# A change to a kernel

A Trainium2 kernel in Tile for eight cores. Each change is traced through the code before it is run; then its result is given, and at the end why.

## The inputs

From the reference program:

~~~python
D_MODEL = 2048
BATCH = 1
SEQ = 256
DEPTH = 1
CHUNK = 64
Q_BLOCK = 128
ROPE_THETA = 10000.0
EPS = 1e-6
DA_HEADS = 8
DA_HEAD_DIM = 128
DA_V_DIM = 2 * DA_HEAD_DIM
DA_QK_WIDTH = DA_HEADS * 2 * DA_HEAD_DIM
DA_WIDTH = DA_HEADS * DA_V_DIM
RW_HEAD_DIM = 64
RW_HEADS = D_MODEL // RW_HEAD_DIM
RW_WIDTH = RW_HEADS * RW_HEAD_DIM
RW_DECAY_RANK = max(32, int(round(math.sqrt(D_MODEL) * 1.8 / 32)) * 32)
RW_AAA_RANK = max(32, int(round(math.sqrt(D_MODEL) * 1.8 / 32)) * 32)
RW_GATE_RANK = max(32, int(round(0.6 * D_MODEL ** 0.8 / 32)) * 32)
RW_GN_EPS = 1e-5 * RW_HEAD_DIM
RW_TOTAL = 3 * RW_WIDTH + RW_DECAY_RANK + RW_AAA_RANK + RW_GATE_RANK
D_FF = -(-8 * D_MODEL // (3 * 256)) * 256
OFF_DA_Q = 0
OFF_DA_K = OFF_DA_Q + DA_QK_WIDTH
OFF_DA_V = OFF_DA_K + DA_QK_WIDTH
OFF_RW = OFF_DA_V + DA_WIDTH
OFF_GATE = OFF_RW + RW_TOTAL
N_IN = OFF_GATE + 2 * D_MODEL
kernel_name = "hybrid_diffattn_rwkv7_gated_block"
~~~

The reference program's inputs, by name, type and shape, before any split over the cores:

~~~text
x: bfloat16 [1, 256, 2048]
w_in: bfloat16 [1, 2048, 16832]
b_gate: bfloat16 [1, 4096]
g_mix_pre: bfloat16 [1, 2048]
g_mix_post: bfloat16 [1, 2048]
g_ffn_pre: bfloat16 [1, 2048]
g_ffn_post: bfloat16 [1, 2048]
da_lambda_q: bfloat16 [1, 2, 128]
da_lambda_k: bfloat16 [1, 2, 128]
da_subln_g: bfloat16 [1, 256]
rw_mu: bfloat16 [1, 6592]
rw_w0: bfloat16 [1, 2048]
rw_w_up: bfloat16 [1, 96, 2048]
rw_a0: bfloat16 [1, 2048]
rw_a_up: bfloat16 [1, 96, 2048]
rw_g_up: bfloat16 [1, 256, 2048]
rw_k_k: bfloat16 [1, 2048]
rw_k_a: bfloat16 [1, 2048]
rw_r_k: bfloat16 [1, 32, 64]
rw_ln_w: bfloat16 [1, 2048]
rw_ln_b: bfloat16 [1, 2048]
w_branch_a: bfloat16 [1, 2048, 2048]
w_branch_b: bfloat16 [1, 2048, 2048]
w_out: bfloat16 [1, 2048, 2048]
w_ffn_in: bfloat16 [1, 2048, 11264]
w_ffn_out: bfloat16 [1, 5632, 2048]
~~~

## The kernel

This version passes the check below. Parts that the changes do not touch are left out, as marked.

~~~python
import math
import numpy as np
import ml_dtypes
import concourse.bass as bass
from concourse import mybir
from contextlib import ExitStack
ACT = mybir.ActivationFunctionType
ALU = mybir.AluOpType
AX = mybir.AxisListType
BF = mybir.dt.bfloat16
F32 = mybir.dt.float32
ALL8 = ("core_a", "core_b", "hbm")
def input_shard_spec():
    c3 = (None, None, ALL8)
    c2 = (None, ALL8)
    return {
        "w_branch_a": c3, "w_branch_b": c3, "w_out": (None, ALL8, None), "w_ffn_out": c3,
        "rw_w_up": c3, "rw_a_up": c3, "rw_g_up": c3,
        "rw_w0": c2, "rw_a0": c2, "rw_k_k": c2, "rw_k_a": c2,
        "rw_r_k": (None, ALL8, None), "rw_ln_w": c2, "rw_ln_b": c2,
        "g_ffn_post": c2,
    }
# ... lines 23 to 47 left out
    data = np.concatenate([a.astype(np.float32) for _, a in parts], 1).astype(ml_dtypes.bfloat16)
    return data, offs
def kernel(tc, ins, outs):
    nc = tc.nc
    V, S, G, PE, SY = nc.vector, nc.scalar, nc.gpsimd, nc.tensor, nc.sync
    out = outs[0]
    mm = PE.matmul
    P = 128
    with tc.sbuf_pool(name="cst", bufs=1) as cp, \
# ... lines 57 to 61 left out
        def acc_tile(name):
            return pacc.tile([P, 2, 256], F32, name=name, tag="acc")
        def rw_tile(name, shape=(P, 512), dt=F32):
            return prw.tile(list(shape), dt, name=name, tag="rw")
        def at_tile(name, shape=(P, 512), dt=F32):
            return pat.tile(list(shape), dt, name=name, tag="at")
# ... lines 68 to 72 left out
        xt = p1.tile([P, 2, 2048], BF, name="xt", tag="big")
        LOW = ap.tile([P, 8, 256], BF, name="LOW", tag="LOW")
        cont = ap.tile([P, 4096], BF, name="cont", tag="cont")
# ... lines 76 to 79 left out
        OA = ap.tile([P, 2, 8, 256], BF, name="OA", tag="OA")
        NW = 8
        def wtile(name):
            return wp.tile([P, 16, 256], BF, name=name, tag="w", bufs=NW)
        data, offs = _consts()
        cst_d = nc.inline_tensor(data, name="cst_tab")
        cst = cp.tile([P, data.shape[1]], BF, name="cst")
        def C(n):
            o, w = offs[n]
            return cst[:, o:o + w]
        pra = p1.tile([16, 128], BF, name="pra")
        prm = p1.tile([P, 128], BF, name="prm")
        prm2 = p1.tile([36, 128], BF, name="prm2")
        pT2 = cp.tile([P, 36], F32, name="pT2")
        onesb = cp.tile([P, 128], BF, name="onesb")
# ... lines 95 to 105 left out
        W = ins["w_in"][0].rearrange("(k p) c -> p k c", p=P)
        wlow = ap.tile([P, 16, 128], BF, name="wlow", tag="wl")
        for i in range(2):
            SY.dma_start(out=wlow[:, i * 8:i * 8 + 8, :], in_=W[:, i * 8:i * 8 + 8, bass.ds(pid * 56 + 12288, 128)])
        def load_w_dyn(name, off, pieces=2):
            t = wtile(name)
            n = 16 // pieces
            for i in range(pieces):
                SY.dma_start(out=t[:, i * n:(i + 1) * n, :],
                             in_=W[:, i * n:(i + 1) * n, bass.ds(pid * 256 + off, 256)])
            return t
        def vrow(r, apv, n):
            G.dma_start(out=prm[r:r + n, :], in_=apv.rearrange("(r c) -> r c", c=128))
# ... lines 119 to 142 left out
        onesf = cp.tile([P, 128], F32, name="onesf")
        V.memset(onesf[:], 1.0)
        kcon = cp.tile([P, 4], F32, name="kcon")
# ... lines 146 to 149 left out
        mhalf = cp.tile([P, 16], F32, name="mhalf")
# ... lines 151 to 153 left out
        if True:
            sem_i = [0]
            def bcast(dst, src, pattern, acquire):
                s = cc.sems[sem_i[0]]
                sem_i[0] += 1
                inc = cc.remote_dma_broadcast_einops(dst, src, remote_sem=s, repeat=pattern)
                cc.wait_inc(s, inc, acquire=[acquire])
            man = ExitStack()
            man.enter_context(tc.manual_schedule(engines={mybir.EngineType.PE, mybir.EngineType.Activation, mybir.EngineType.DVE}))
            xg = p1.tile([P, 16, 256], BF, name="xg", tag="xg")
            gmT = cp.tile([P, 16], F32, name="gmT")
            S.preload_act_table_set("natural_log_exp_and_others")
            warm = at_tile("warm")
            def spin(n):
                for _ in range(n):
                    mm(warm[:, 0:128], onesb[:], onesb[:], start=True, stop=True)
            spin(22)
            pT = cp.tile([P, 128], F32, name="pT")
            def pv(j):
                return pT[:, j:j + 1]
            ss = cp.tile([P, 2], F32, name="ss")
            ss4 = cp.tile([P, 2, 4], F32, name="ss4")
            rstd = cp.tile([P, 2], F32, name="rstd")
            tsrc = {}
            KB = (0, 1, 2, 3)
            KO = [kb * 4 + i for kb in KB for i in range(4)]
# ... lines 180 to 182 left out
            for i, kb in enumerate(KB):
# ... lines 184 to 189 left out
                for t in range(2):
                    junk = p1.tile([P, 1024], BF, name="junk", tag="junk")
                    S.activation(junk[:, 0:512], xt[:, t, kb * 512:(kb + 1) * 512], ACT.Square, accum_out=ss4[:, t, i:i + 1])
            for i, k in enumerate(KO):
                if i < 15:
                    V.tensor_scalar(xg[:, k, :], tsrc[k], gmT[:, k:k + 1], None, ALU.mult)
                else:
                    S.activation(xg[:, k, :], tsrc[k], ACT.Copy, scale=gmT[:, k:k + 1])
            V.tensor_reduce(ss[:], ss4[:], AX.X, ALU.add)
            S.activation(rstd[:], ss[:], ACT.Ln, scale=1.0 / 2048, bias=kcon[:, 1:2])
            S.activation(rstd[:], rstd[:], ACT.Exp, scale=-0.5)
            S.preload_act_table_set("exp_and_others")
            spin(10)
            dg = cp.tile([P, 2, 128], F32, name="dg", tag="dg")
            def proj(ps, w, c0, lo=0, hi=16):
                for i in range(lo, hi):
                    k = KO[i]
                    mm(ps, w[:, k, c0:c0 + 128], xg[:, k, :], start=i == 0, stop=i == 15)
            lps = at_tile("lps", (P, 256))
            proj(lps[:], wlow, 0, 0, 8)
            spin(6)
            proj(lps[:], wlow, 0, 8, 16)
            for t in range(2):
                V.tensor_scalar(dg[:, t, :], eye, rstd[:, t:t + 1], None, ALU.mult)
# ... lines 214 to 216 left out
            dp = cp.tile([P, 32], F32, name="dp")
            V.tensor_scalar(dp[:, 0:6], pT[:, 48:54], -1.0, 1.0, ALU.mult, ALU.add)
            V.tensor_scalar(dp[:, 6:7], pT[:, 72:73], -1.0, 1.0, ALU.mult, ALU.add)
            rps = at_tile("rps", (P, 256))
            mm(rps[:], onesf[:], dg[:].rearrange("p a b -> p (a b)"), start=True, stop=True)
            rbc = cp.tile([P, 256], F32, name="rbc")
            V.tensor_copy(rbc[:], rps[:])
            def dv(j):
                return dp[:, j:j + 1]
            def shift_mix(dst, ps, mu, om, n=P, pm=None):
                pb = tp.tile([P, 258], BF, name="pb", bufs=3)
                pm = pm or tp.tile([P, 256], BF, name="pm", bufs=3)
                G.memset(pb[:, 1:2], 0.0)
                V.tensor_tensor(pb[:, 2:258], ps, rbc[:], ALU.mult)
                V.tensor_scalar(pm[:], pb[:, 1:257], mu, None, ALU.mult)
                V.scalar_tensor_tensor(dst, pb[0:n, 2:258], om[0:n], pm[0:n, :], ALU.mult, ALU.add)
            lowx = ap.tile([64, 256], BF, name="lowx")
            shift_mix(lowx[:], lps[:], pv(72), dv(6), 64, cp.tile([P, 256], BF, name="pml", tag="gpost"))
            bcast(LOW[0:64], lowx[:], "R p f -> S p R f", LOW[:])
            gpost = cp.tile([P, 256], BF, name="gpost", tag="gpost")
            SY.dma_start(out=gpost[:], in_=ins["g_ffn_post"][0:1].broadcast_to([P, 256]))
            wr = load_w_dyn("wr", 6144)
            wv = load_w_dyn("wv", 10240)
            SY.dma_start(out=cst[:, 768:], in_=cst_d[:, 768:])
            lam_t = p1a.tile([P, 4, 128], BF, name="lam_t")
            SY.dma_start(out=lam_t[:, 0:2, :], in_=ins["da_lambda_q"][0:1].broadcast_to([P, 2, 128]))
            SY.dma_start(out=lam_t[:, 2:4, :], in_=ins["da_lambda_k"][0:1].broadcast_to([P, 2, 128]))
            SY.dma_start(out=gup[24:56, 0, :], in_=gu[0:32, :])
            SY.dma_start(out=gup[0:56, 1:5, :], in_=gu[32:256, :].rearrange("(s p) c -> p s c", p=56))
            wq = load_w_dyn("wq", 0)
            wkk = load_w_dyn("wkk", 2048)
            xow = ap.tile([32, 2048], BF, name="xow", tag="wl")
# ... lines 249 to 253 left out
            def load_w_st(name, src):
                t = wtile(name)
                sv = src.rearrange("(k p) c -> p k c", p=P)
                for i in range(2):
                    SY.dma_start(out=t[:, i * 8:(i + 1) * 8, :], in_=sv[:, i * 8:(i + 1) * 8, :])
                return t
            wba = load_w_st("wba", ins["w_branch_a"][0])
            wbb = load_w_st("wbb", ins["w_branch_b"][0])
            wo_t = wtile("wo")
            wo = wo_t[:].rearrange("p a b -> p (a b)").rearrange("p (k c) -> p k c", k=2)
            wov = ins["w_out"][0].rearrange("(k p) c -> p k c", p=P)
            for i in range(2):
                SY.dma_start(out=wo[:, :, i * 1024:(i + 1) * 1024], in_=wov[:, :, i * 1024:(i + 1) * 1024])
            FI = ins["w_ffn_in"][0].rearrange("(k p) c -> p k c", p=P)
# ... lines 268 to 278 left out
            V.tensor_scalar(dp[:, 12:14], pT[:, 60:62], 0.5, None, ALU.mult)
            V.tensor_scalar(dp[:, 14:16], pT[:, 60:62], -0.5, 1.0, ALU.mult, ALU.add)
            V.tensor_scalar(dp[:, 20:22], pT[:, 75:77], 0.8, None, ALU.mult)
            rx = p1.tile([P, 2, 256], BF, name="rx")
            kx = p1.tile([P, 2, 256], BF, name="kx")
            vx = p1.tile([P, 2, 256], BF, name="vx")
            thl = p1a.tile([P, 2, 256], BF, name="thl")
            kk = p1a.tile([P, 512], BF, name="kk", tag="kk")
            sq = p1.tile([P, 512], BF, name="sq", tag="sq")
# ... lines 288 to 296 left out
            thw = p1a.tile([P, 512], F32, name="thw", tag="thw")
            tha = p1a.tile([P, 512], BF, name="tha", tag="tha")
# ... lines 299 to 318 left out
            nn = p1.tile([P, 512], F32, name="nn", tag="nn")
# ... lines 320 to 323 left out
            L = p1a.tile([P, 512], F32, name="L", tag="L")
# ... lines 325 to 327 left out
            rn = p1a.tile([P, 512], BF, name="rn", tag="rn")
            Gp = p1.tile([P, 512], BF, name="Gp", tag="Gp")
            Gm = p1.tile([P, 512], BF, name="Gm")
            Gx = p1.tile([P, 512], BF, name="Gx", tag="Gx")
            GC = cp.tile([P, 8], F32, name="GC")
# ... lines 333 to 338 left out
            pr = p1.tile([P, 1024], BF, name="pr", tag="junk")[:, 0:516].rearrange("p (a b) -> p a b", a=2)
            def evac_r(f, a):
                G.memset(pr[:, f, 1:2], 0.0)
                V.tensor_tensor(pr[:, f, 2:258], a[:, 0, :], rbc[:], ALU.mult)
            Kz = p1.tile([P, 2, 512], BF, name="Kz")
            Bz = p1.tile([P, 2, 512], BF, name="Bz")
            G.memset(Bz[:], 0.0)
            G.memset(Kz[:], 0.0)
            an = p1a.tile([P, 512], BF, name="an")
            G.tensor_scalar(an[:], tha[:], -0.5, -0.5, ALU.mult, ALU.add)
            ak = p1a.tile([P, 512], BF, name="ak")
# ... lines 350 to 357 left out
            AR = p1.tile([P, 4, 2, 128], BF, name="AR")
            def v4(t):
                return t[:].rearrange("p (a b) -> p a b", b=128)
# ... lines 361 to 365 left out
            for p in range(2):
                sl = slice(64 * p, 64 * p + 64)
                kz_ = V.tensor_tensor(Kz[sl, p, :], kp[sl, :], Gm[sl, :], ALU.mult)
            mask_us = C("ups").unsqueeze(1).broadcast_to([P, 4, 128])
            mask_ui = C("upi").unsqueeze(1).broadcast_to([P, 4, 128])
            mask_lo = C("lo").unsqueeze(1).broadcast_to([P, 4, 128])
            mask_bd = C("bd").unsqueeze(1).broadcast_to([P, 2, 128])
            ABK = p1.tile([P, 8, 4, 128], BF, name="ABK", tag="big")
            ABs, AKs, ABr, AKr = ([ABK[:, 2 * j + T] for T in range(2)] for j in range(4))
            Wc = p1.tile([P, 2, 4, 64], BF, name="Wc", tag="Gp")
            Uu = p1.tile([P, 2, 4, 64], BF, name="Uu", tag="Gx")
            Vz = p1.tile([P, 2, 2, 2, 128], BF, name="Vz")
            G.memset(Vz[:], 0.0)
            Khz = p1.tile([P, 2, 2, 2, 128], BF, name="Khz")
            Bhz = p1.tile([P, 2, 2, 2, 128], BF, name="Bhz")
            G.memset(Khz[:], 0.0)
            G.memset(Bhz[:], 0.0)
            Vu = p1.tile([P, 2, 2, 128], BF, name="Vu")
            Z01 = [tp.tile([P, 4, 128], BF, name=f"Z{T}") for T in range(2)]
            scale = 128 ** -0.5
            cr = p1.tile([P, 256], BF, name="cr")
            sr = p1.tile([P, 256], BF, name="sr")
            vt = p1.tile([P, 2, 256], BF, name="vt")
            ros = [p1.tile([P, 2, 256], BF, name=f"ro{i}") for i in range(2)]
            qr, kr = ros
            gate = [ap.tile([P, 2, 256], BF, name=f"gate{i}") for i in range(2)]
            late = []
            def gate_act():
                while late:
                    dst, gp = late.pop(0)
                    S.activation(gp[:], gp[:], ACT.Exp, scale=-1.0)
                    S.activation(gp[:], gp[:], ACT.Ln, bias=onesf[:, 0:1])
                    S.activation(dst, gp[:], ACT.Exp, scale=-1.0)
            def fillgen():
                for i, w in enumerate((wq, wkk)):
                    a = acc_tile(f"qk{i}")
                    for f in range(2):
                        for k in range(16):
                            mm(a[:, f, :], w[:, k, f * 128:(f + 1) * 128], xg[:, k, :], start=k == 0, stop=k == 15)
                            if k < 15 or f == 0:
                                yield
                    if i == 0:
                        with tc.issue_after((kz_).ins):
                            V.tensor_tensor(cr[:], C("cos"), rbc[:], ALU.mult)
                            V.tensor_tensor(sr[:], C("sin"), rbc[:], ALU.mult)
                    ro = ros[i]
                    rb = tp.tile([P, 2, 256], BF, name="rb", bufs=1)
                    qb = tp.tile([P, 2, 256], BF, name="qb", bufs=1)
# ... lines 414 to 416 left out
                    V.tensor_tensor(rb[64:128], qb[0:64], sr[0:64].unsqueeze(1).broadcast_to([64, 2, 256]), ALU.mult)
                    V.tensor_tensor(ro[:], ro[:], rb[:], ALU.add)
                    yield
                for t in range(2):
                    a = acc_tile(f"vv{t}")
                    for k in range(16):
                        mm(a[:, 0, :], xg[:, k, t * 128:(t + 1) * 128], wvv[:, k, :], start=k == 0, stop=k == 15)
# ... lines 424 to 427 left out
                for i, w in enumerate((wga, wgb)):
                    for f in range(2):
                        a = acc_tile(f"g{i}{f}")
                        for k in range(16):
                            mm(a[:, 0, :], w[:, k, f * 128:(f + 1) * 128], xg[:, k, :], start=k == 0, stop=k == 15)
                            if k < 15:
                                yield
                        gp = p1a.tile([P, 256], F32, name=f"gp{i}{f}", tag="tha" if f == 0 else "rn") if i == 0 else p1.tile([P, 256], F32, name=f"gp{i}{f}")
                        V.tensor_tensor(gp[:], a[:, 0, :], rbc[:], ALU.mult)
                        V.tensor_scalar(gp[:], gp[:], pT2[:, 32 + 2 * i + f:33 + 2 * i + f], -40.0, ALU.add, ALU.max)
                        late.append((gate[i][:, f, :], gp))
                        yield
            fg = fillgen()
            def fill(n):
                for _ in range(n):
                    if next(fg, 0) == 0:
                        break
            def amat(dst, Xz, T, part, mask):
                ps = rw_tile("amps", (P, 4, 128))
                for f in range(2):
                    for p in range(2):
                        o = f * 256 + T * 128
                        mm(ps[:, f * 2 + p, :], Xz[:, p, o:o + 128], AR[:, f * 2 + T, part, :], start=True, stop=True)
                V.tensor_tensor(dst, ps[:], mask, ALU.mult)
            def chunk_solve(T):
                amat(ABs[T], Bz, T, 0, mask_us)
# ... lines 454 to 458 left out
                XX = tp.tile([P, 4, 128], BF, name=f"XX{T}")
# ... lines 460 to 463 left out
                Z = Z01[T]
                yield
                XT = ABs[T]
                def av():
                    ps = rw_tile("avps", (P, 4, 64))
                    for f in range(2):
                        for p in range(2):
                            mm(ps[:, f * 2 + p, :], AKs[T][:, f * 2 + p, :], Vu[:, T, f, p * 64:p * 64 + 64], start=True, stop=True)
                    S.copy(Z[:, :, 64:128], ps[:])
# ... lines 473 to 475 left out
                def sqx(X, XT, lev):
                    nxt = nx = None
                    if lev < 5:
# ... lines 479 to 481 left out
                        nxt = tp.tile([P, 4, 128], BF, name=f"XT{T}")
                        S.copy(nxt[:], xtp[:])
                        if lev < 4:
# ... lines 485 to 487 left out
                            nx = tp.tile([P, 4, 128], BF, name=f"XX{T}")
                            S.copy(nx[:], xp[:])
                    return nxt, nx
                def addz(XT, Z, lev):
                    zps = rw_tile("zps", (P, 4, 128))
                    for h in range(4):
                        mm(zps[:, h, :], XT[:, h, :], Z[:, h, :], start=True, stop=True)
                    if lev < 5:
                        zn = tp.tile([P, 4, 128], BF, name=f"Z{T}")
                        V.tensor_tensor(zn[:], zps[:], Z[:], ALU.add)
                        return zn
                    V.tensor_tensor(Wc[:, T], zps[:, :, 0:64], Z[:, :, 0:64], ALU.add)
                    V.tensor_tensor(Uu[:, T], zps[:, :, 64:128], Z[:, :, 64:128], ALU.add)
                lev0 = 0
                if T == 0:
# ... lines 503 to 506 left out
                    vmix()
                    fill(6)
                    av()
                    fill(6)
                    Z = addz(XT, Z, 0)
                    yield
                    Z = addz(XT1, Z, 1)
                    yield
                    XT, XX = XT2, XX2_
                    lev0 = 2
                for lev in range(lev0, 6):
                    nxt, nx = sqx(XX, XT, lev)
                    Z = addz(XT, Z, lev)
                    XT, XX = nxt, nx
                    yield
            def rparts(T):
                for dst, Xz in ((AKr[T], Kz), (ABr[T], Bz)):
                    amat(dst, Xz, T, 1, mask_ui)
            xoT = cp.tile([P, 2, 16, 16], BF, name="xoT")
            xog = cp.tile([P, 2, 16, 16], BF, name="xog", tag="rbx")
            gpp = cp.tile([P, 16], F32, name="gpp")
            ll = cp.tile([P, 2, 128], F32, name="ll", tag="dg")
            l2 = cp.tile([P, 2], F32, name="l2")
            lam = cp.tile([P, 1], F32, name="lam")
            oaT = ap.tile([P, 2, 2, 128], BF, name="oaT")
            def lam_own():
                xops = at_tile("xops", (P, 16, 32), BF)
                for k in range(16):
                    PE.transpose(xops[:, k, :], xow[:, k * 128:(k + 1) * 128], eye[0:32, 0:32])
                S.copy(xoT[:].rearrange("p t f b -> p f t b"), xops[:].rearrange("p f (t b) -> p f t b", t=2))
                p2s = at_tile("p2s", (P, 36))
                mm(p2s[:], prm2[:], eye[0:36, 0:36], start=True, stop=True)
                V.tensor_copy(pT2[:], p2s[:])
                lo_ = ExitStack()
                lo_.enter_context(tc.issue_after((kz_).ins))
                V.tensor_tensor(gpp[:], pT2[:, 0:16], pT2[:, 16:32], ALU.mult)
                for T in range(2):
                    V.tensor_tensor(xog[:, T], xoT[:, T], pT2[:, 16:32].unsqueeze(2).broadcast_to([P, 16, 16]), ALU.mult)
                V.tensor_tensor(ll[:], lam_t[:, 0:2, :], lam_t[:, 2:4, :], ALU.mult)
                V.tensor_reduce(l2[:], ll[:], AX.X, ALU.add)
                lo_.close()
                S.activation(l2[:], l2[:], ACT.Exp)
                V.tensor_tensor(lam[:], l2[:, 1:2], l2[:, 0:1], ALU.subtract)
                V.tensor_scalar(lam[:], lam[:], -0.2, None, ALU.add)
            def softmax(t):
                nk = 128 * (t + 1)
                sps = at_tile("sps", (P, 2, 256))
                for c in range(2):
                    mm(sps[:, c, 0:nk], qr[:, c, t * 128:(t + 1) * 128], kr[:, c, 0:nk], start=True, stop=False)
                    mm(sps[:, c, 0:nk], C("mL"), C("mR")[:, 256 - nk:256], start=False, stop=True)
                nb = tp.tile([P, 2], F32, name="nb")
                V.tensor_reduce(nb[:], sps[:, :, 0:nk], AX.X, ALU.max, negate=True)
                V.tensor_scalar(nb[:], nb[:], scale, None, ALU.mult)
                pe = tp.tile([P, 2, 256], F32, name="pe", bufs=1)
                sm = tp.tile([P, 2], F32, name="sm")
                yield
                for c in range(2):
                    S.activation(pe[:, c, 0:nk], sps[:, c, 0:nk], ACT.Exp, scale=scale, bias=nb[:, c:c + 1], accum_out=sm[:, c:c + 1])
                V.reciprocal(sm[:], sm[:])
                V.tensor_tensor(sm[:, 1:2], sm[:, 1:2], lam[:], ALU.mult)
                pd = tp.tile([P, 256], BF, name="pd")
                V.tensor_scalar(pe[:, 0, 0:nk], pe[:, 0, 0:nk], sm[:, 0:1], None, ALU.mult)
                V.scalar_tensor_tensor(pd[:, 0:nk], pe[:, 1, 0:nk], sm[:, 1:2], pe[:, 0, 0:nk], ALU.mult, ALU.add)
                yield
                tps = at_tile("ptps", (P, 2, 128), BF)
                pdT = tp.tile([P, 2, 128], BF, name="pdT")
                for b in range(t + 1):
                    PE.transpose(tps[:, b, :], pd[:, b * 128:(b + 1) * 128], eye)
                S.copy(pdT[:, 0:t + 1, :], tps[:, 0:t + 1, :])
                yield
                ops_ = at_tile("ops", (P, 256))
                for b in range(t + 1):
                    mm(ops_[:], pdT[:, b, :], vt[:, b, :], start=b == 0, stop=b == t)
                so = tp.tile([P, 1], F32, name="so")
                rs = tp.tile([P, 1], F32, name="rs")
                oj = tp.tile([P, 256], BF, name="oj", bufs=1)
                S.activation(oj[:], ops_[:], ACT.Square, accum_out=so[:])
                S.activation(rs[:], so[:], ACT.Ln, scale=1.0 / 256, bias=kcon[:, 0:1])
                S.activation(rs[:], rs[:], ACT.Exp, scale=-0.5)
                on = tp.tile([P, 256], BF, name="on", bufs=1)
                V.tensor_scalar(on[:], ops_[:], rs[:], None, ALU.mult)
                yield
                otp = at_tile("otp", (P, 2, 128), BF)
                for f in range(2):
                    PE.transpose(otp[:, f, :], on[:, f * 128:(f + 1) * 128], eye)
                for f in range(2):
                    S.activation(oaT[:, t, f, :], otp[:, f, :], ACT.Copy, scale=dv(20 + f))
                bcast(OA[:, t], oaT[:, t].rearrange("p a b -> p (a b)"), "R p f -> S p R f", OA[:, t])
                yield
            Gh = p1.tile([P, 512], BF, name="Gh")
            Kh = p1.tile([P, 512], BF, name="Kh", tag="Kh")
            Bh = p1.tile([P, 512], BF, name="Bh", tag="Bh")
            gT = p1.tile([P, 512], BF, name="gT")
            rkr = p1.tile([P, 512], BF, name="rkr")
            DG = p1.tile([P, 3, 2, 128], BF, name="DG")
            Gmm = p1.tile([P, 3, 2, 128], BF, name="Gmm")
            M1 = p1.tile([P, 3, 2, 128], BF, name="M1")
            def hats():
                V.tensor_tensor(Gh[:].rearrange("p (c t) -> p c t", t=64), Gm[:].rearrange("p (c t) -> p c t", t=64),
                                GC[:].unsqueeze(2).broadcast_to([P, 8, 64]), ALU.mult)
                V.tensor_tensor(Bh[:], kb_[:], Gh[:], ALU.mult)
                V.tensor_tensor(Kh[:], kp[:], Gh[:], ALU.mult)
            def hatz(src, dst):
                tps = rw_tile("tps", (P, 4, 128), BF)
                for T in range(2):
                    for f in range(2):
                        o = f * 256 + T * 128
                        PE.transpose(tps[:, T * 2 + f, :], src[:, o:o + 128], eye)
                for q in range(2):
                    sl = slice(64 * q, 64 * q + 64)
                    S.copy(dst[sl, q].rearrange("p a b c -> p (a b) c"), tps[sl])
            def lowgate():
                zg = at_tile("zg", (P, 2, 256))
                for f in range(2):
                    for s in range(5):
                        mm(zg[:, f, :], gup[:, s, f * 128:(f + 1) * 128], sgl[:, s, :], start=s == 0, stop=s == 4)
                S.copy(gT[:], zg[:].rearrange("p a b -> p (a b)"))
            def bonus():
                bv = p1a.tile([P, 512], BF, name="bv", tag="kk")
                bps = at_tile("bps")
                mm(bps[:], C("bd"), rkr[:], start=True, stop=True)
                V.tensor_tensor(bv[:], bps[:], vx[:].rearrange("p a b -> p (a b)"), ALU.mult)
                for f in range(2):
                    sl = slice(f * 256, f * 256 + 256)
                    V.scalar_tensor_tensor(bv[:, sl], bv[:, sl], pv(66 + f), gT[:, sl], ALU.add, ALU.mult)
                for f in range(2):
                    sl = slice(f * 256, f * 256 + 256)
                    V.tensor_scalar(gT[:, sl], gT[:, sl], pv(64 + f), None, ALU.mult)
                return bv
            ARv = AR[:].rearrange("p (f t) a b -> p t f a b", f=2)
            ST = [None, Gmm[:, 0]]
            def chunk_state(c):
                T, q = c // 2, c % 2
                ps = rw_tile("gps", (P, 2, 128))
                for f in range(2):
                    mm(ps[:, f, :], Khz[:, q, T, f, :], Vu[:, T, f, :], start=True, stop=False)
                    mm(ps[:, f, :], Bhz[:, q, T, f, :], Uu[:, T, 2 * f:2 * f + 2, :].rearrange("p a b -> p (a b)"), start=False, stop=True)
                V.tensor_tensor(Gmm[:, c], ps[:], mask_bd, ALU.mult)
                if c:
                    ps = rw_tile("mps", (P, 2, 128))
                    for f in range(2):
                        mm(ps[:, f, :], Wc[:, T, 2 * f:2 * f + 2, :].rearrange("p a b -> p (a b)"), Bhz[:, q, T, f, :], start=True, stop=False)
                        mm(ps[:, f, :], eye, DG[:, c, f, :], start=False, stop=True)
                    V.tensor_tensor(M1[:, c], ps[:], mask_bd, ALU.mult)
            def chain(c):
                ps = rw_tile("sps", (P, 2, 128))
                for f in range(2):
                    mm(ps[:, f, :], eye, Gmm[:, c, f, :], start=True, stop=False)
                    mm(ps[:, f, :], M1[:, c, f, :], ST[c][:, f, :], start=False, stop=True)
                sn = p1.tile([P, 2, 128], BF, name=f"S{c + 1}")
                V.tensor_copy(sn[:], ps[:])
                ST.append(sn[:])
            def pad(T):
                for dz, du in ((Wz2, Wc), (Uz2, Uu)):
                    dzf = dz[:, T].rearrange("p (f c) i -> p f (c i)", f=2)
                    duf = du[:, T].rearrange("p (f c) i -> p f c i", f=2)
                    S.copy(dzf[:, :, 0:64], duf[:, :, 0, :])
                    S.copy(dzf[:, :, 192:256], duf[:, :, 1, :])
            def rhat(T):
                ps = rw_tile("rhps", (P, 2, 128))
                for f in range(2):
                    for p in range(2):
                        mm(ps[:, f, :], Wz2[:, T, 2 * f + p, :], ABr[T][:, 2 * f + p, :], start=p == 0, stop=p == 1)
                V.tensor_tensor(Rh[:, T], ps[:], ARv[:, T, :, 1, :], ALU.add)
            vlt = p1.tile([P, 2, 2, 128], F32, name="vlt", tag="nn")
            ysqt = p1.tile([P, 2, 2, 128], BF, name="ysqt", tag="sq")
            def y_out(T):
                ysq = ysqt[:, T]
                yt = acc_tile(f"yt{T}")
                yv = yt[:, 0, :].rearrange("p (f t) -> p f t", f=2)
                for f in range(2):
                    yps = yv[:, f, :]
                    for p in range(2):
                        mm(yps, Vz[:, T, f, p, :], AKr[T][:, 2 * f + p, :], start=p == 0, stop=False)
                    mm(yps, Uz2[:, T, 2 * f, :], ABr[T][:, 2 * f, :], start=False, stop=False)
                    for q in range(2):
                        c = 2 * T + q
                        if c:
                            mm(yps[:, q * 64:q * 64 + 64], ST[c][:, f, :], Rh[:, T, f, q * 64:q * 64 + 64],
                               start=False, stop=False, skip_group_check=True)
                    mm(yps, Uz2[:, T, 2 * f + 1, :], ABr[T][:, 2 * f + 1, :], start=False, stop=True)
                S.activation(ysq, yv, ACT.Square)
                yield
                vps = at_tile("varps", (P, 2, 128))
                mm(vps[:], C("bd"), ysq, start=True, stop=True)
                vl = vlt[:, T]
                S.activation(vl, vps[:], ACT.Ln, scale=1.0 / 64, bias=kcon[:, 3:4])
                rg = p1.tile([P, 2, 128], BF, name=f"rg{T}")
                S.activation(rg[:], vl, ACT.Exp, scale=-0.5)
                V.tensor_tensor(rg[:], rg[:], glv[:, T], ALU.mult)
                ob = ap.tile([P, 2, 128], BF, name=f"ob{T}")
                V.tensor_tensor(ob[:], yv, rg[:], ALU.mult)
                V.tensor_tensor(ob[:], ob[:], prv[:, T], ALU.add)
                bcast(OB[:, T], ob[:].rearrange("p a b -> p (a b)"), "R p f -> S p R f", OB[:, T])
                yield
            mA = ap.tile([P, 2, 2, 128], BF, name="mA")
            m2 = ap.tile([P, 2, 2, 128], BF, name="m2")
            def branch_a(T, f):
                ts = slice(T * 128, T * 128 + 128)
                a = rw_tile(f"bra{T}{f}", (P, 2, 256))
                for k in range(16):
                    mm(a[:, 0, 0:128], wba[:, k, f * 128:f * 128 + 128], OA[:, T, k // 2, (k % 2) * 128:(k % 2) * 128 + 128], start=k == 0, stop=k == 15)
                V.tensor_tensor(mA[:, T, f, :], gate[0][:, f, ts], a[:, 0, 0:128], ALU.mult)
            def branch_b(T, only=None):
                ts = slice(T * 128, T * 128 + 128)
                for f in (range(2) if only is None else (only,)):
                    a = rw_tile(f"brb{T}{f}", (P, 2, 256))
                    for k in range(16):
                        mm(a[:, 0, 0:128], wbb[:, k, f * 128:f * 128 + 128], OB[:, T, k // 2, (k % 2) * 128:(k % 2) * 128 + 128], start=k == 0, stop=k == 15)
                    mB = tp.tile([P, 128], F32, name="mB", bufs=1)
                    V.tensor_tensor(mB[:], gate[1][:, f, ts], a[:, 0, 0:128], ALU.mult)
                    V.tensor_tensor(m2[:, T, f, :], mA[:, T, f, :], mB[:], ALU.add)
# ... lines 719 to 737 left out
            def rs16(st, name, T):
                ln = cp.tile([P, 16], F32, name=name + "l", tag="rsl")
                r_ = cp.tile([P, 16], F32, name=name)
                S.activation(ln[:], st[:], ACT.Ln, scale=1.0 / 2048, bias=kcon[:, 1:2])
                S.activation(r_[:], ln[:], ACT.Exp, scale=-0.5)
                return r_
            x1s = [None, None]
            def norm(T):
# ... lines 746 to 757 left out
                x1 = ap.tile([P, 16, 16], BF, name=f"x1{T}")
                r1x = r1[:].unsqueeze(1).broadcast_to([P, 16, 16])
                V.tensor_tensor(hg, sq2, r1x, ALU.mult)
                V.tensor_tensor(hg, hg, xog[:, T], ALU.add)
                bcast(H2[:, T], hg.rearrange("p a b -> p (a b)"), "R p f -> S p R f", H2[:, T])
                V.tensor_tensor(mg, mg, r1x, ALU.mult)
                V.tensor_tensor(x1[:], mg, xoT[:, T], ALU.add)
                S.activation(sq2, x1[:], ACT.Square)
                x1s[T] = x1
# ... lines 767 to 773 left out
            def vmix():
                for T in range(2):
                    S.copy(Z01[T][:, :, 0:64], tps[:, 2 * T:2 * T + 2, :].rearrange("p a (b c) -> p (a b) c", b=2))
                vps = at_tile("vps", (P, 4, 128))
                for T in range(2):
                    for f in range(2):
                        mm(vps[:, T * 2 + f, :], vx[:, f, T * 128:(T + 1) * 128], C("cen"), start=True, stop=True)
                S.copy(Vu[:].rearrange("p a b c -> p (a b) c"), vps[:])
            tps = rw_tile("tps", (P, 4, 128), BF)
            for T in range(2):
                for f in range(2):
                    PE.transpose(tps[:, T * 2 + f, :], AR[:, f * 2 + T, 0, :], eye)
            g0, g1 = chunk_solve(0), chunk_solve(1)
            next(g0)
            next(g0)
            a20 = acc_tile("a20")
            proj(a20[:, 0, :], wv, 0, 0, 14)
            next(g0)
            proj(a20[:, 0, :], wv, 0, 14, 16)
            shift_mix(vx[:, 0, :], a20[:, 0, :], pv(52), dv(4))
            evac_r(0, a00)
            evac_r(1, a01)
            a21 = acc_tile("a21")
            proj(a21[:, 0, :], wv, 128, 0, 8)
            next(g0)
            proj(a21[:, 0, :], wv, 128, 8, 16)
            shift_mix(vx[:, 1, :], a21[:, 0, :], pv(53), dv(5))
            man.close()
            man.enter_context(tc.manual_schedule(engines={mybir.EngineType.PE, mybir.EngineType.Activation}))
            Vzf = Vz[:].rearrange("p a b c d -> p (a b) (c d)")
            Vuf = Vu[:].rearrange("p a b c -> p (a b) c")
            fill(6)
            next(g0)
            G.tensor_copy(Vzf[:, :, 0:64], Vuf[:, :, 0:64])
            G.tensor_copy(Vzf[:, :, 192:256], Vuf[:, :, 64:128])
            Uz2 = p1a.tile([P, 2, 4, 128], BF, name="Uz2", tag="L")
            Wz2 = p1a.tile([P, 2, 4, 128], BF, name="Wz2", tag="thw")
            G.memset(Uz2[:], 0.0)
            G.memset(Wz2[:], 0.0)
            for c in (1, 2):
                for f in range(2):
                    G.tensor_scalar(DG[:, c, f, :], eye, GC[:, f * 4 + c:f * 4 + c + 1], None, ALU.mult)
            fill(6)
            next(g0)
            with tc.issue_after((kz_).ins):
                for f in range(2):
                    pm = tp.tile([P, 256], BF, name="pm", bufs=3)
                    V.tensor_scalar(pm[:], pr[:, f, 1:257], pv(48 + f), None, ALU.mult)
                    V.scalar_tensor_tensor(rx[:, f, :], pr[:, f, 2:258], dv(f), pm[:], ALU.mult, ALU.add)
                V.tensor_scalar(sgl[:], sgl[:], 0.5, 0.5, ALU.mult, ALU.add)
                hats()
                V.tensor_tensor(AR[:, :, 1, :], rx[:].rearrange("p f (t b) -> p (f t) b", b=128), v4(Gp), ALU.mult)
            fill(6)
            next(g0)
            lowgate()
            next(g0)
            lam_own()
            next(g1)
            fill(4)
            next(g0)
            fill(8)
            rparts(0)
            fill(4)
            next(g0)
            next(g1)
            hatz(Kh, Khz)
            hatz(Bh, Bhz)
            Rh = p1.tile([P, 2, 2, 128], BF, name="Rh", tag="Kh")
            colA.close()
            OB = ap.tile([P, 2, 8, 256], BF, name="OB", tag="cont")
            H2 = ap.tile([P, 2, 8, 256], BF, name="H2")
            R2 = ap.tile([P, 2, 8, 16], F32, name="R2")
            RX = [ap.tile([P, 8, 256], BF, name="RX0", tag="LOW"), ap.tile([P, 8, 256], BF, name="RX1", tag="wl")]
            x1d = [nc.dram_tensor(f"x1_all{T}", [128, 2048], BF) for T in range(2)]
            colO = ExitStack()
            cc = colO.enter_context(tc.collective(replica_groups=[list(range(8))], shared_outs=[
                OA[:], OB[:], RX[0][:], RX[1][:], H2[:], R2[:]], sems=10))
            sem_i[0] = 0
            pad(0)
            s0, s1 = softmax(0), softmax(1)
            fill(8)
            next(g1)
            rhat(0)
            chunk_state(0)
            for f in range(2):
                V.scalar_tensor_tensor(rkr[:, f * 256:(f + 1) * 256], rx[:, f, :], pv(62 + f), kp[:, f * 256:(f + 1) * 256], ALU.mult, ALU.mult)
            bv = bonus()
            glv = gT[:].rearrange("p (f t b) -> p t f b", f=2, b=128)
            prv = bv[:].rearrange("p (f t b) -> p t f b", f=2, b=128)
            y0, y1 = y_out(0), y_out(1)
            fill(6)
            next(y0)
            next(g1)
            fill(4)
            next(y0)
            next(s0)
            fill(4)
            next(s0)
            next(g1)
            fill(8)
            chunk_state(1)
            next(s0)
            fill(8)
            next(g1)
            next(s1)
            next(s0)
            fill(10)
            chain(1)
            next(s1)
            next(s0)
            fill(10)
            next(g1)
            rparts(1)
            fill(8)
            next(s1)
            gate_act()
            fill(10)
            next(s1)
            next(g1)
            pad(1)
            fill(10)
            gate_act()
            next(s1)
            fill(8)
            rhat(1)
            chunk_state(2)
            fill(100)
            gate_act()
            chain(2)
            branch_a(0, 0)
# ... lines 904 to 907 left out
            SRC0 = p1.tile([P, 16, 256], BF, name="SRC0", tag="xg")
            def nbuf(T):
                if T == 0:
                    return [SRC0[:, 8 + i, :].rearrange("p (a b) -> p a b", a=16) for i in range(4)]
                return [p2.tile([P, 16, 16], BF, name=f"nb{i}")[:] for i in range(4)]
            mix(0, SRC0[:, 0:8, :].rearrange("p s (f t) -> p s f t", t=16))
# ... lines 914 to 917 left out
            ph1.close()
            p2 = ph2.enter_context(tc.sbuf_pool(name="ph2", bufs=1, reuse_waits="tile"))
            tp = ph2.enter_context(tc.sbuf_pool(name="tp2", bufs=2, reuse_waits="tile"))
            SRC1 = p2.tile([P, 8, 16, 16], BF, name="SRC1")
            F1 = [p2.tile([P, 8, 4, 128], BF, name=f"F1{T}") for T in range(2)]
            F2 = [p2.tile([P, 8, 128], BF, name=f"F2{T}") for T in range(2)]
            F3 = [p2.tile([P, 9, 128], BF, name=f"F3{T}") for T in range(2)]
            Y = [p2.tile([P, 8, 258], BF, name=f"Y{t}") for t in range(2)]
# ... lines 926 to 933 left out
            w5 = p2.tile([P, 16, 2, 64], BF, name="w5")
            FO = ins["w_ffn_out"][0].rearrange("(r c) n -> r c n", c=704)
# ... lines 936 to 948 left out
            X1 = p2.tile([P, 2, 2048], BF, name="X1")
            def x1_out(T):
                x1t = p2.tile([16, 2048], BF, name=f"x1t{T}")
                for h in range(2):
                    xps = at_tile(f"x1ps{T}{h}", (16, 8, 128), BF)
                    for f in range(8):
                        PE.transpose(xps[:, f, :], x1s[T][:, h * 8 + f, :], eye)
                    V.tensor_copy(x1t[:, h * 1024:(h + 1) * 1024], xps[:].rearrange("p a b -> p (a b)"))
                bcast(x1d[T][:, :], x1t[:], "R p f -> S (R p) f", x1d[T][:, :])
                SY.dma_start(out=X1[:, T, :], in_=x1d[T][:, :])
            def dstage():
                colO.close()
                c_ = ph2.enter_context(tc.collective(replica_groups=[list(range(8))], shared_outs=shared, sems=10))
                sem_i[0] = 0
                return c_
            def glu(dst, gps, ups, r2g, r2u, n, shape):
                g = tp.tile([P, 256], F32, name="gg")
                sg = tp.tile([P, 256], BF, name="gs")
                u = tp.tile([P, 256], BF, name="uu")
                def v(t):
                    w = t[0:n, 0:shape * 128]
                    return w if shape == 1 else w.rearrange("p (a b) -> p a b", b=128)
                V.tensor_tensor(v(g), gps, r2g, ALU.mult)
                ls = S.activation(v(sg), v(g), ACT.Silu)
                V.tensor_tensor(v(u), ups, r2u, ALU.mult)
                V.tensor_tensor(dst, v(sg), v(u), ALU.mult)
                return ls
            def lg(i, gu_, k):
                if i < 4:
                    return wfi[i // 2][gu_][:, k, (i % 2) * 128:(i % 2) * 128 + 128]
                return w45[gu_][:, k, 64:192]
            def v16(ps):
                return ps.rearrange("p (a b) -> p a b", b=16)
            fo = [[p2.tile([P, 4, 128], BF, name=f"fo0{T}"), p2.tile([P, 128], BF, name=f"fo1{T}"), p2.tile([64, 128], BF, name=f"fo2{T}")] for T in range(2)]
            h2s = [H2[:, T].rearrange("p r (f t) -> p r f t", t=16) for T in range(2)]
            r2s = [R2[:, T].rearrange("p a b -> p (a b)") for T in range(2)]
            def ff_in(T, b):
                h2 = h2s[T]
                r2x = r2s[T].unsqueeze(1).broadcast_to([P, 2, 128])
                a = rw_tile(f"ff{T}{b}", (P, 2, 256))
                av = a[:].rearrange("p j (i t) -> p j i t", t=128)
                for i in range(2):
                    for j in range(2):
                        for k in range(16):
                            mm(v16(av[:, j, i, :]), lg(2 * b + i, j, k), h2[:, :, k, :], start=k == 0, stop=k == 15)
                    yield
                glu(fo[T][0][:, 2 * b:2 * b + 2, :], av[:, 0], av[:, 1], r2x, r2x, P, 2)
                yield
            def ff_z(T):
                h2, r2 = h2s[T], r2s[T]
                a = rw_tile(f"ffz{T}", (P, 2, 256))
                for j in range(2):
                    for k in range(16):
                        mm(v16(a[:, j, 0:128]), lg(4, j, k), h2[:, :, k, :], start=k == 0, stop=k == 15)
                for k in range(16):
                    mm(v16(a[:, 0, 128:256]), w5[:, k].rearrange("p a b -> p (a b)"), h2[:, :, k, :], start=k == 0, stop=k == 15)
                glu(fo[T][1][:], a[:, 0, 0:128], a[:, 1, 0:128], r2, r2, P, 1)
                return glu(fo[T][2][:], a[0:64, 0, 128:256], a[64:128, 0, 128:256], r2[0:64], r2[64:128], 64, 1)
            def f_ag1(T):
                bcast(F1[T][:].rearrange("p r t f -> p r (t f)"), fo[T][0][:].rearrange("p t f -> p (t f)"), "R p f -> S p R f", F1[T][:])
            def f_ag2(T):
                bcast(F2[T][:], fo[T][1][:], "R p f -> S p R f", F2[T][:])
                sm_ = cc.sems[sem_i[0]]
                sem_i[0] += 1
                inc = cc.remote_dma_broadcast_einops(F3[T][0:64, 1:9, :], fo[T][2][:], remote_sem=sm_, repeat="R p f -> S p R f")
                inc += cc.remote_dma_broadcast_einops(F3[T][64:128, 0:8, :], fo[T][2][:], remote_sem=sm_, repeat="R p f -> S p R f")
                cc.wait_inc(sm_, inc, acquire=[F3[T][:]])
# ... lines 1016 to 1020 left out
            def run(T, b, mid=None, late=None):
                g = ff_in(T, b)
                next(g)
                if mid:
                    next(mid)
                next(g)
                if late:
                    next(late)
                next(g)
# ... lines 1030 to 1058 left out
            def ffn_out(t):
# ... lines 1060 to 1072 left out
                yg = p2.tile([P, 258], BF, name=f"yg{t}")
                yj = tp.tile([P, 256], BF, name="yj")
                ysum = tp.tile([P, 1], F32, name="ysum")
# ... lines 1076 to 1080 left out
            def final(t):
                sst = tp.tile([P, 1], F32, name="sst")
                V.tensor_reduce(sst[:], Y[t][:, :, 256:258], AX.XY, ALU.add)
                rr_ = tp.tile([P, 1], F32, name="rr_")
                S.activation(rr_[:], sst[:], ACT.Ln, scale=1.0 / 2048, bias=kcon[:, 1:2])
                S.activation(rr_[:], rr_[:], ACT.Exp, scale=-0.5)
                ot = p2.tile([P, 8, 256], BF, name=f"ot{t}")
# ... lines 1088 to 1103 left out
~~~

## The check

Each version is built for the chip and then run in the instruction-level simulator with its race detector on. The run must end, and the outputs must be finite and agree with the reference within bounds. A version can fail by a data race, a semaphore race, a deadlock, NaN or inf, wrong values, a read of memory that it has not written, or a refusal by the build. The simulator fills memory that was never written with NaN and refuses most reads of bytes that still belong to an earlier tile. Tile gives a tile its slot at its first write; tiles of one tag take their slots in the order in which the code first writes them, while other ready work may be reordered; a deadlock over slots is found when the kernel is built. The race detector takes semaphore waits and drains, with what follows from them, as order. Queue order serves between TensorE's matmuls and transposes, except in the row-tile case below; on another engine it does not order a compute instruction's write after an earlier compute instruction's read, whatever the distance. It also counts as data races, when nothing orders them, two engines on one PSUM bank and 32-partition quadrant, reads included; two matmuls from different row tiles of one tiling mode into one bank and quadrant; and two Pool instructions in which different Q7 cores both read or both write the same 16 partitions, the cores being counted from each operand's start partition. A wait on an engine's compute instruction covers its earlier compute instructions. Most reads of SBUF or PSUM bytes last written under another tensor's name are refused, padding included.

## Change 1, to the kernel above

~~~diff
--- before.py
+++ after.py
@@ -229,7 +229,7 @@
                 G.memset(pb[:, 1:2], 0.0)
                 V.tensor_tensor(pb[:, 2:258], ps, rbc[:], ALU.mult)
                 V.tensor_scalar(pm[:], pb[:, 1:257], mu, None, ALU.mult)
-                V.scalar_tensor_tensor(dst, pb[0:n, 2:258], om[0:n], pm[0:n, :], ALU.mult, ALU.add)
+                return V.scalar_tensor_tensor(dst, pb[0:n, 2:258], om[0:n], pm[0:n, :], ALU.mult, ALU.add)
             lowx = ap.tile([64, 256], BF, name="lowx")
             shift_mix(lowx[:], lps[:], pv(72), dv(6), 64, cp.tile([P, 256], BF, name="pml", tag="gpost"))
             bcast(LOW[0:64], lowx[:], "R p f -> S p R f", LOW[:])
@@ -405,7 +405,7 @@
                             if k < 15 or f == 0:
                                 yield
                     if i == 0:
-                        with tc.issue_after((kz_).ins):
+                        with tc.issue_after((vx_).ins):
                             V.tensor_tensor(cr[:], C("cos"), rbc[:], ALU.mult)
                             V.tensor_tensor(sr[:], C("sin"), rbc[:], ALU.mult)
                     ro = ros[i]
@@ -538,7 +538,7 @@
                 mm(p2s[:], prm2[:], eye[0:36, 0:36], start=True, stop=True)
                 V.tensor_copy(pT2[:], p2s[:])
                 lo_ = ExitStack()
-                lo_.enter_context(tc.issue_after((kz_).ins))
+                lo_.enter_context(tc.issue_after((vx_).ins))
                 V.tensor_tensor(gpp[:], pT2[:, 0:16], pT2[:, 16:32], ALU.mult)
                 for T in range(2):
                     V.tensor_tensor(xog[:, T], xoT[:, T], pT2[:, 16:32].unsqueeze(2).broadcast_to([P, 16, 16]), ALU.mult)
@@ -779,6 +779,8 @@
                     for f in range(2):
                         mm(vps[:, T * 2 + f, :], vx[:, f, T * 128:(T + 1) * 128], C("cen"), start=True, stop=True)
                 S.copy(Vu[:].rearrange("p a b c -> p (a b) c"), vps[:])
+            a20 = acc_tile("a20")
+            proj(a20[:, 0, :], wv, 0, 0, 8)
             tps = rw_tile("tps", (P, 4, 128), BF)
             for T in range(2):
                 for f in range(2):
@@ -786,8 +788,7 @@
             g0, g1 = chunk_solve(0), chunk_solve(1)
             next(g0)
             next(g0)
-            a20 = acc_tile("a20")
-            proj(a20[:, 0, :], wv, 0, 0, 14)
+            proj(a20[:, 0, :], wv, 0, 8, 14)
             next(g0)
             proj(a20[:, 0, :], wv, 0, 14, 16)
             shift_mix(vx[:, 0, :], a20[:, 0, :], pv(52), dv(4))
@@ -797,12 +798,12 @@
             proj(a21[:, 0, :], wv, 128, 0, 8)
             next(g0)
             proj(a21[:, 0, :], wv, 128, 8, 16)
-            shift_mix(vx[:, 1, :], a21[:, 0, :], pv(53), dv(5))
+            vx_ = shift_mix(vx[:, 1, :], a21[:, 0, :], pv(53), dv(5))
             man.close()
             man.enter_context(tc.manual_schedule(engines={mybir.EngineType.PE, mybir.EngineType.Activation}))
             Vzf = Vz[:].rearrange("p a b c d -> p (a b) (c d)")
             Vuf = Vu[:].rearrange("p a b c -> p (a b) c")
-            fill(6)
+            fill(12)
             next(g0)
             G.tensor_copy(Vzf[:, :, 0:64], Vuf[:, :, 0:64])
             G.tensor_copy(Vzf[:, :, 192:256], Vuf[:, :, 64:128])
@@ -815,7 +816,7 @@
                     G.tensor_scalar(DG[:, c, f, :], eye, GC[:, f * 4 + c:f * 4 + c + 1], None, ALU.mult)
             fill(6)
             next(g0)
-            with tc.issue_after((kz_).ins):
+            with tc.issue_after((vx_).ins):
                 for f in range(2):
                     pm = tp.tile([P, 256], BF, name="pm", bufs=3)
                     V.tensor_scalar(pm[:], pr[:, f, 1:257], pv(48 + f), None, ALU.mult)
@@ -823,21 +824,20 @@
                 V.tensor_scalar(sgl[:], sgl[:], 0.5, 0.5, ALU.mult, ALU.add)
                 hats()
                 V.tensor_tensor(AR[:, :, 1, :], rx[:].rearrange("p f (t b) -> p (f t) b", b=128), v4(Gp), ALU.mult)
-            fill(6)
+            next(g1)
             next(g0)
+            fill(4)
+            next(g0)
+            next(g1)
             lowgate()
             next(g0)
-            lam_own()
+            rparts(0)
             next(g1)
             fill(4)
             next(g0)
-            fill(8)
-            rparts(0)
-            fill(4)
-            next(g0)
-            next(g1)
             hatz(Kh, Khz)
             hatz(Bh, Bhz)
+            lam_own()
             Rh = p1.tile([P, 2, 2, 128], BF, name="Rh", tag="Kh")
             colA.close()
             OB = ap.tile([P, 2, 8, 256], BF, name="OB", tag="cont")
@@ -851,7 +851,7 @@
             sem_i[0] = 0
             pad(0)
             s0, s1 = softmax(0), softmax(1)
-            fill(8)
+            fill(6)
             next(g1)
             rhat(0)
             chunk_state(0)
@@ -864,36 +864,32 @@
             fill(6)
             next(y0)
             next(g1)
-            fill(4)
+            fill(6)
             next(y0)
+            fill(6)
+            next(g1)
             next(s0)
-            fill(4)
+            fill(8)
+            chunk_state(1)
             next(s0)
             next(g1)
             fill(8)
-            chunk_state(1)
             next(s0)
-            fill(8)
-            next(g1)
             next(s1)
-            next(s0)
             fill(10)
             chain(1)
             next(s1)
             next(s0)
             fill(10)
-            next(g1)
             rparts(1)
-            fill(8)
+            next(s1)
+            next(s0)
+            fill(10)
+            next(s1)
+            pad(1)
+            fill(10)
             next(s1)
             gate_act()
-            fill(10)
-            next(s1)
-            next(g1)
-            pad(1)
-            fill(10)
-            gate_act()
-            next(s1)
             fill(8)
             rhat(1)
             chunk_state(2)
~~~

### Trace

1. The diff in order.
- `shift_mix` now returns its last `V.scalar_tensor_tensor`.
- `fillgen` (cr, sr), `lam_own` (gpp, xog, ll, l2) and the rx/hats block: `issue_after` names `vx_` instead of `kz_`.
- `a20` (tag acc) and `proj` steps 0-8 move ahead of the `tps` transposes (rw); steps 8-14 stay.
- `vx_` is bound to the second vx `shift_mix`.
- `fill(6)` becomes `fill(12)`.
- First schedule block: `next(g0)`, `next(g1)`, `rparts(0)`, `lam_own` and the fills are reordered.
- Second schedule block: g1, s0, s1, `chunk_state(1)`, `pad(1)`, `gate_act` and the fills are reordered. These touch Wc, Uu, Wz2, Uz2, qr, kr, gate.

2. The returned instruction. Is `vx_` bound before its first use? The uses are in `fillgen` (after the first 32 steps), in the rx block and in `lam_own`. The `fill` calls printed run from `vmix` or after `vx_ = shift_mix(...)`; `vmix` is reached in a g0 segment after its first `yield`. Trip 32 of `fg` needs far more than two `fill(6)` calls, so the name exists. The instruction is on DVE like the ones queued behind it, and its inputs (a21, pb, pm) come from wv and xg, not from cr, rx, hats or lam. No cycle is formed.

3. `a20` moved up. Can its slot wait on something PE issues later? It takes an acc slot. `evac_r(0, a00)` and `evac_r(1, a01)`, which read a00 and a01, followed `a20`'s first matmul before the change and still do. Older acc readers are in left-out lines; AR, which the transposes read, is written on the way to them. The printed lines show no new wait in a circle. The group in `a20` runs steps 0-8, 8-14, 14-16 with `start=i == 0` and `stop=i == 15`, in its own tile, so the interleaved rw tiles do not share its bank.

4. g0 trips. Before: 2, 1, 1 ahead of `man.close()`, then after fill(6), fill(6), fill(6), `lowgate`, fill(4), and fill(4) following `rparts(0)`: 10. After: 4, then after fill(12) the 5th, fill(6) the 6th, the 7th behind `next(g1)`, fill(4) the 8th, `lowgate` the 9th, fill(4) the 10th. Ten in both, so `pad(0)` still follows level 5 of T=0.

5. g1 trips. Is chunk 1 still driven to its end? The lines from `g0, g1 = chunk_solve(0), chunk_solve(1)` to `branch_a(0, 0)` are all printed, so the calls before `pad(1)` can be counted.
- Before: after `lam_own()` (1), after `rparts(0)`…`next(g0)` (2), before `rhat(0)` (3), after the first `next(y0)` (4), after the second `next(s0)` (5), after fill(8) (6), before `rparts(1)` (7), before `pad(1)` (8).
- After: before the 7th g0 trip (1), after the 8th (2), after `rparts(0)` (3), before `rhat(0)` (4), after the first `next(y0)` (5), after the added fill(6) (6), after the second `next(s0)` (7).
- The added and removed lines agree: first block one removed, two added; second block three removed, one added. The net is minus one.

6. What the missing trip does. Part of `chunk_solve` is left out, so the number of its early yields is not shown. It follows from the passing version. The loop `for lev in range(lev0, 6)` ends each trip with `yield`, and nothing is printed or left out between it and `def rparts`. Level 5 therefore runs in the segment ending at the last yield. `next(g1)` has no default, so a passing version that calls it 8 times needs at least 8 yields. Level 5 then runs in the 8th segment or a later one, and Wc and Uu of T=1 being needed at `pad(1)` makes it the 8th. With seven calls the generator stops at the yield after level 4.

7. Who else writes those bytes? `addz` at `lev < 5` writes only a `Z{T}` tile. The writes are `V.tensor_tensor(Wc[:, T], ...)` and `V.tensor_tensor(Uu[:, T], ...)` at level 5. g0 writes `[:, 0]`; no other printed line writes `[:, 1]`. Could a left-out line call g1 again? Lines 904 to 907 come after `pad(1)`, `rhat(1)` and `chunk_state(2)`, too late for their reads.

8. The reads. `pad(1)` does `S.copy(dzf[:, :, 0:64], duf[:, :, 0, :])` from `Wc[:, 1]` and `Uu[:, 1]`. Each tile is [P, 2, 4, 64] BF, 1024 bytes per partition; T=1 is bytes 512 to 1023. Wc has tag "Gp" and Uu tag "Gx", whose earlier tiles Gp and Gx are [P, 512] BF, also 1024 bytes. The T=0 writes give Wc and Uu their slots, but the upper 512 bytes still hold Gp and Gx under the old names. `pad(1)` reads them and is refused; no schedule can put a missing write ahead of it. `chunk_state(2)` would read the same halves.

9. Softmax trips. s0 is called five times and s1 five times, both matching the five yields. `lam_own` now follows `hatz`, yet still precedes `colA.close()` and softmax's read of `lam`.

10. Fill count before the first `next(s0)`, where qr and kr are read. Two 32-step rounds make kr: 64 steps. Before: 6+6+6+4+8+4+8+6+4 = 52, plus 12 in `vmix`, is 64. After: 12+6+4+4+6+6+6+6 = 50, plus 12, is 62. If the left-out lines of `chunk_solve` and `fillgen` add no further step, kr's last add would be emitted after softmax's matmul reads it. Those lines are unseen, so this one stays possible only. It would again be a read of a tile not yet written.

11. `gate_act` loses one call, but the call after `fill(100)` drains `late` before `branch_a(0, 0)` reads gate[0]. `chunk_state(1)` needs Uu and Wc of T=0 only, done by the 10th g0 trip. `rparts(0)` needs AR part 1, written in the rx block ahead of it.

12. Ranking. Certain on every schedule is the read by `pad(1)` of the halves of Wc and Uu that level 5 of chunk 1 never writes. The possible early read of kr would belong to the same class. No deadlock or race emerged from the printed moves. The forecast is a refusal for reading memory still holding another tile's data.

Verdict before the run: it reads memory that it has not written, or goes out of bounds (chance of passing: 4 in 100).

### Result

The version read memory that it had not written, or went out of bounds.

~~~text
concourse.bass_interp.WorkerFailure: Worker process crashed during simulation: 1 (exit code 1), 2 (exit code 1), 3 (exit code 1), 4 (exit code 1), 5 (exit code 1), 6 (exit code 1), 7 (exit code 1), 8 (exit code 1)
Worker 1 raised RuntimeError: Attempt to read data for sbuf tensor ro1_566 (id: 96) accessed memory that's uninitialized
(The other workers' errors are in this exception's `raised`, and on stderr.)
~~~

## Trying a fix

Step 10 found it: `ro1` in the message is `kr`, and the 62 printed fill steps ahead of the first `next(s0)` are two short of the 64 that emit its last add. The same patch mends the second fault, the eighth `next(g1)` that steps 5 to 8 found missing before `pad(1)`.

~~~diff
--- before.py
+++ after.py
@@ -867,5 +867,5 @@
             fill(6)
             next(y0)
-            fill(6)
+            fill(8)
             next(g1)
             next(s0)
@@ -882,4 +882,5 @@
             next(s0)
             fill(10)
+            next(g1)
             rparts(1)
             next(s1)
~~~

The count ahead of the first softmax trip returns to the 64 of the passing version, so `kr` is written first. Chunk 1 again gets eight trips, and level 5 writes `Wc[:, 1]` and `Uu[:, 1]` before `pad(1)`. The fourth trips of s0 and s1 follow 90 and 110 steps, enough for `vt` if each `vv` round takes 16. The added trip takes one more rw slot whose reader follows directly. A race in the reordered blocks remains the main risk. Chance of passing: 86 in 100.

The patched version passed the check.

The patched version passed, which fits both mends but proves neither hunk alone: no run tried the added `next(g1)` by itself, and nothing was run on a chip. The two extra steps cure the reported fault by emitting the writes of `kr` first. What is given up is one removal of the change, the `next(g1)` before `rparts(1)`. The forecast's 16 steps per `vv` round is a guess at left-out lines.

## Why change 1 failed

In straight code, Tile by itself makes a read wait only on a write that the code emits before it. `fillgen` needs 32 `next` calls per weight (16 + 15 inside the matmul loops, one after the last add), so the last add of `kr` comes in call 64. Before the change the schedule made 52 steps, plus the two `fill(6)` beside `av()` in `chunk_solve`: exactly 64, with no step to spare among the printed lines. These counts take the left-out lines of `fillgen` to add no `yield`, and those of `chunk_solve` no `fill`, before that point; the message and the passing patch fit this.

The same rule holds for the second fault: the level 5 writes of chunk 1 exist only once `g1` has been driven to them. No run's message showed that one.

A chip would be harmed too, though that was not run: the code has the scores use whatever bytes lie at `kr` before the rotated keys are stored.

The trace in hindsight. The forecast named the right class, but its leading cause was not the one reported. The deciding step was step 10, left there as "possible only".

Step 10's "12 in `vmix`" is false: those two `fill(6)` calls stand in `chunk_solve`, after the `vmix()` call and around `av()`. Step 2's statement that the printed `fill` calls "run from `vmix`" is false for the same reason. The sums 64 and 62 recount correctly. The result settles the doubt about the left-out lines: whatever they hold, they did not make up the shortfall.

Step 12's ranking put `pad(1)` first, but the first `next(s0)` is emitted well before `pad(1)`, and its read was the one reported.

Steps 5 to 8 found a second fault, seven calls of `g1` where eight are needed. It rests on an inference about the partly left-out `chunk_solve`, and no message shows it. The patched version has eight calls before `pad(1)`.

To carry over. When a change moves or resizes the `fill` and `next` calls that interleave generators, count the steps each generator has made before every first read of what it writes, and expect the earliest shortfall in emission order to be the likeliest one reported first.
